# A change to a kernel

A Trainium2 kernel in Tile. Each change is traced through the code before it is run; then its result is given, and at the end why.

## The inputs

From the reference program:

~~~python
D_MODEL = 1024
BATCH = 1
SEQ = 1024
DEPTH = 1
GRID_W = 64
ATT_HEADS = 8
ATT_KV_HEADS = 2
ATT_HEAD_DIM = 64
ATT_WIDTH = ATT_HEADS * ATT_HEAD_DIM
ATT_KV_WIDTH = ATT_KV_HEADS * ATT_HEAD_DIM
ROPE_AXIS_DIM = ATT_HEAD_DIM // 2
ROPE_THETA = 10000.0
Q_BLOCK = 128
HG_HEADS = 4
HG_F_DIM = 128
HG_I_DIM = 128
HG_F_WIDTH = HG_HEADS * HG_F_DIM
HG_WIDTH = HG_HEADS * HG_I_DIM
HG_CHUNK = 64
MIN_FORGET = 1e-6
N_BRANCHES = 2
N_EXPERTS = 16
EC_CAPACITY_FACTOR = 2
EXPERT_FF = 2048
NORM_EPS = 1e-6
IN_SPLITS = (ATT_WIDTH, ATT_KV_WIDTH, ATT_KV_WIDTH,
             HG_F_WIDTH, HG_F_WIDTH, HG_F_WIDTH,
             HG_WIDTH, HG_WIDTH,
             N_BRANCHES * D_MODEL)
IN_WIDTH = sum(IN_SPLITS)
kernel_name = "hybrid_gqa_hgrn2_ecmoe_encoder"
_drawn_inputs = setup_inputs
def setup_inputs(seed: int = 0) -> dict:
    key = jax.random.key(seed)
    ks = jax.random.split(key, 20)
    L, D = DEPTH, D_MODEL
    f32 = jnp.float32
    def nrm(k, shape, fan_in, scale=1.0):
        return jax.random.normal(k, shape, f32) * (scale * fan_in ** -0.5)
    def gain(k, shape):
        return 1.0 + 0.02 * jax.random.normal(k, shape, f32)
    return {
        "x": jax.random.normal(ks[0], (BATCH, SEQ, D), f32),
        "c": jax.random.normal(ks[1], (BATCH, D), f32),
        "ada_w": nrm(ks[2], (L, D, 6 * D), D, 0.5),
        "ada_b": 0.02 * jax.random.normal(ks[3], (L, 6 * D), f32),
        "norm_mix_w": gain(ks[4], (L, D)),
        "norm_ffn_w": gain(ks[5], (L, D)),
        "w_in": nrm(ks[6], (L, D, IN_WIDTH), D),
        "q_norm_w": gain(ks[7], (L, ATT_HEAD_DIM)),
        "k_norm_w": gain(ks[8], (L, ATT_HEAD_DIM)),
        "hg_lower_bounds": jax.random.normal(ks[9], (L, 2, HG_F_WIDTH), f32),
        "hg_norm_w": gain(ks[10], (L, HG_I_DIM)),
        "w_branch_att": nrm(ks[11], (L, ATT_WIDTH, D), ATT_WIDTH),
        "w_branch_hg": nrm(ks[12], (L, HG_WIDTH, D), HG_WIDTH),
        "w_out": nrm(ks[13], (L, D, D), D),
        "w_router": nrm(ks[14], (L, D, N_EXPERTS), D),
        "w_exp_gate": nrm(ks[15], (L, N_EXPERTS, D, EXPERT_FF), D),
        "w_exp_up": nrm(ks[16], (L, N_EXPERTS, D, EXPERT_FF), D),
        "w_exp_down": nrm(ks[17], (L, N_EXPERTS, EXPERT_FF, D), EXPERT_FF),
    }
def setup_inputs(seed=0):
    import zlib
    import numpy as np
    out = dict(_drawn_inputs(seed))
    spreads = {}
    factors = {'ada_b': 4.483,
     'norm_mix_w': 8.0,
     'norm_ffn_w': 8.0,
     'q_norm_w': 8.0,
     'k_norm_w': 8.0,
     'hg_norm_w': 8.0}
    for name, (base, spread) in spreads.items():
        noise = np.random.default_rng([zlib.crc32(name.encode()), seed]).standard_normal(out[name].shape)
        drawn = base * np.exp(spread * noise) if base else spread * noise
        out[name] = __import__('jax').numpy.asarray(drawn.astype(out[name].dtype))
    for name, factor in factors.items():
        out[name] = (out[name] * factor).astype(out[name].dtype)
    return out
~~~

## The kernel

This version passes the check below. Parts that the changes do not touch are left out, as marked.

~~~python
from contextlib import ExitStack, contextmanager
import numpy as np
import concourse.bass as bass
import concourse.tile as tile
from concourse import mybir
from concourse._compat import with_exitstack
F32 = mybir.dt.float32
F32R = mybir.dt.float32r
BF16 = mybir.dt.bfloat16
I32 = mybir.dt.int32
U32 = mybir.dt.uint32
U8 = mybir.dt.uint8
AF = mybir.ActivationFunctionType
ALU = mybir.AluOpType
AX = mybir.AxisListType
PSUM = bass.MemoryType.PSUM
DRAM = bass.MemoryType.DRAM
P = 128
D = 1024
S = 1024
KT = D // P
NT = S // P
HD = 64
FF = 2048
NE = 16
CAP = 128
EPS = 1e-6
# ... lines 28 to 31 left out
def trunk(ctx, tc, t, out, dbg=None):
# ... lines 33 to 45 left out
    def load(dst, src):
        return nc.sync.dma_start(dst, src)
    def store(dst, src):
        return nc.gpsimd.dma_start(dst, src)
    const = ctx.enter_context(tc.tile_pool(name="const", bufs=1))
    dram = ctx.enter_context(tc.tile_pool(name="dram", bufs=1, space=DRAM))
    hpool = ctx.enter_context(tc.tile_pool(name="hpool", bufs=1))
    mix = ctx.enter_context(ExitStack())
    wst = mix.enter_context(tc.tile_pool(name="wst", bufs=1))
# ... lines 55 to 59 left out
    def in_order(*engines):
# ... lines 61 to 64 left out
        prev = {}
        for i in traced[start:]:
            if i.engine in engines:
                if i.engine in prev:
                    tc.add_manual_dep(i, prev[i.engine].name,
                                      mybir.DependencyInfo(mybir.DependencyClass.NoSync, mybir.DependencyReason.DATA))
                prev[i.engine] = i
    def split(src, hi, lo, eng=None):
        first = nc.scalar.copy(hi, src)
        (eng or nc.vector).tensor_tensor(lo, src, hi.bitcast(F32), ALU.subtract)
        return first
    WB = dict(wr=3, wh=4, wl=4)
    def wraw(srcs, kk):
        n = 1024 // kk
        raw = wst.tile([P, kk, n], F32, name="wr", bufs=WB["wr"])
# ... lines 80 to 86 left out
    def wunit(srcs, kk, gain=None):
        return wparts(wraw(srcs, kk), kk, gain)
    def wparts(raw, kk, gain=None):
# ... lines 90 to 92 left out
        hi = wst.tile([P, kk, n], F32R, name="wh", bufs=WB["wh"])
        lo = wst.tile([P, kk, n], F32R, name="wl", bufs=WB["wl"])
        split(raw, hi, lo)
        return hi, lo
    def wcols(w, c0, n, k0=0, kk=KT):
        return w[k0 * P:(k0 + kk) * P, c0:c0 + n].rearrange("(k p) n -> p k n", p=P)
    ident = const.tile([P, P], F32, name="ident")
# ... lines 100 to 102 left out
    mhalf = const.tile([P, 8], F32, name="mhalf")
    nc.gpsimd.memset(mhalf, -0.5)
    def rsqrt(dst, ss, n, scale):
        nc.gpsimd.tensor_scalar(dst, ss, scale, EPS, op0=ALU.mult, op1=ALU.add)
        return nc.gpsimd.tensor_tensor(dst, dst, mhalf[:, :n], ALU.pow)
# ... lines 108 to 116 left out
    def h4(name, shape, dt=F32R):
        return hpool.tile(shape, dt, name=name, tag="H", bufs=16)
    ahead = [h4("ahead", [P, 2, 512], F32) for _ in range(KT)]
    hTh = [[h4("hTh", [P, 2, 512]) for _ in range(4)]]
    hTl = [[h4("hTl", [P, 2, 512]) for _ in range(4)]]
    def xT(parts, n, k):
        return parts[n][k // 2][:, k % 2]
    psA_cm = tc.tile_pool(name="psA", bufs=1, space=PSUM)
    psA = psA_cm.__enter__()
    def ps_g():
        return psA.tile([P, 512], F32, name="g", bufs=2)
    def ps_s():
        return psA.tile([P, 512], F32, name="s", bufs=3)
    def ps_t():
        return psA.tile([P, 512], F32, name="t", bufs=2)
    def ps_o():
        return psA.tile([P, 512], F32, name="o", bufs=1)
    att1_cm = tc.tile_pool(name="att1", bufs=1)
# ... lines 135 to 141 stand in the diff
    def gemm_tok(cb, us, part=range(NT // 2)):
        for i2 in part:
            p = ps_g()
            for r in range(2):
                i = 2 * i2 + r
                n, q = divmod(i, 4)
                for k in range(KT):
                    wh, wl = us[k // 4]
                    xh = xT(hTh, n, k)[:, q * P:(q + 1) * P]
                    xl = xT(hTl, n, k)[:, q * P:(q + 1) * P]
                    o = p[:, r * 256:(r + 1) * 256]
                    nc.tensor.matmul(o, xh, wh[:, k % 4], start=k == 0, stop=False)
                    nc.tensor.matmul(o, xh, wl[:, k % 4], start=False, stop=False)
                    nc.tensor.matmul(o, xl, wh[:, k % 4], start=False, stop=k == KT - 1)
            cb(i2, p.rearrange("p (r n) -> p r n", r=2))
    def gemm_feat(c0, cb):
        wh, wl = wunit([wcols(w_in, c0, P)], KT)
        for n in range(2):
            p = ps_g()
            for k in range(KT):
                nc.tensor.matmul(p, wh[:, k], xT(hTh, n, k), start=k == 0, stop=False)
                nc.tensor.matmul(p, wh[:, k], xT(hTl, n, k), start=False, stop=False)
# ... lines 164 to 169 stand in the diff
    d_sg = dram.tile([2 * D, S], F32, name="d_sg")
    d_oa = dram.tile([512, S], F32, name="d_oa")
    d_oh = dram.tile([512, S], F32, name="d_oh")
    d_mod = dram.tile([6, D], F32, name="d_mod")
    def stage(eng, p, dst, func=AF.Copy):
        s = stg.tile(list(p.shape), F32, name="stg", tag="stg", bufs=2)
        if eng is nc.scalar:
            nc.scalar.activation(s, p, func)
        else:
            nc.vector.tensor_copy(s, p)
        store(dst, s)
    def pair(dst, i2):
        return dst[i2 * 256:(i2 + 1) * 256].rearrange("(r p) n -> p r n", p=P)
    def rope(src, i, nh, j):
        st = att1.tile([P, 2, nh], F32, name="rst", bufs=2)
        sq = att1.tile([P, nh, HD], F32, name="rsq", tag="ra", bufs=2)
        sv = src.rearrange("p (h d) -> p h d", h=nh)
        nc.scalar.activation(sq, sv, AF.Square)
        nc.vector.tensor_reduce(st[:, 0], sq, AX.X, ALU.add)
        rsqrt(st[:, 1], st[:, 0], nh, 1.0 / HD)
        a = att1.tile([P, nh, HD], F32, name="ra", tag="ra", bufs=2)
        b = att1.tile([P, nh, HD], F32, name="rb", bufs=2)
        nc.vector.tensor_tensor(a, sv, rt[:, j, 0, i:i + 1].to_broadcast([P, nh, HD]), ALU.mult)
        s5 = src.rearrange("p (h a e d) -> p h a e d", h=nh, a=2, e=2)
        b5 = b.rearrange("p h (a e d) -> p h a e d", a=2, e=2)
        t5 = rt[:, j, 1, i:i + 1].rearrange("p o (a e d) -> p o a e d", a=2, e=2)
        for e in range(2):
            nc.vector.tensor_tensor(b5[:, :, :, e], s5[:, :, :, 1 - e],
                                    t5[:, :, :, e].to_broadcast([P, nh, 2, 16]), ALU.mult)
        nc.vector.tensor_tensor(a, a, b, ALU.add)
        nc.vector.tensor_tensor(b, a, st[:, 1].to_broadcast([P, nh, HD]) if False else
                                st[:, 1].unsqueeze(2).to_broadcast([P, nh, HD]), ALU.mult)
        return b
    def on_q1(i, p):
        stage(nc.scalar, p, d_q1[i * P:(i + 1) * P])
    def on_kv(i, p):
        b = rope(p[:, 0:P], i, 2, 1)
        kk = att1.tile([P, 2, 2, HD], F32R, name="kk", tag="qs", bufs=2)
        ll = att1.tile([P, 2, HD], F32R, name="ll", bufs=2)
        for e in range(2):
            nc.scalar.copy(kk[:, :, e], b)
        nc.vector.tensor_tensor(ll, b, kk[:, :, 0].bitcast(F32), ALU.subtract)
        q = ps_t()
        for g in range(2):
# ... lines 214 to 220 stand in the diff
    with tc.tile_pool(name="start", bufs=1) as sp:
        rows = sp.tile([P, P], F32, name="rows")
        nc.vector.memset(rows, 0.0)
        for o, n, src in ((nb + 16, 8, t["c"].rearrange("l (r p) -> (l r) p", p=P)),
                          (0, nb, t["ada_b"].rearrange("l (r p) -> (l r) p", p=P)),
                          (nb, 8, t["norm_mix_w"].rearrange("l (r p) -> (l r) p", p=P)),
                          (nb + 8, 8, t["norm_ffn_w"].rearrange("l (r p) -> (l r) p", p=P)),
                          (nb + 24, 8, t["hg_lower_bounds"].rearrange("l b (r p) -> (l b r) p", p=P))):
            nc.scalar.dma_start(rows[o:o + n], src)
        cs = sp.tile([P, 3, NT + 1, 16], F32, name="cs")
        nc.scalar.dma_start(cs, t["rope"])
        qw = sp.tile([P, 2, HD], F32, name="qw")
        nc.scalar.dma_start(qw[:, 0], t["q_norm_w"].to_broadcast([P, HD]))
        nc.scalar.dma_start(qw[:, 1], t["k_norm_w"].to_broadcast([P, HD]))
        p = ps_t()
        nc.tensor.transpose(p[:, :P], rows, ident)
        nc.vector.tensor_copy(cols, p[:, :P])
        xs = {}
        def x_load(i):
            xt = sp.tile([P, D], F32, name="xt", bufs=4)
            load(xt, x[i * P:(i + 1) * P])
# ... lines 242 to 248 stand in the diff
            nc.vector.tensor_scalar(xt, xt, st[:, 1:2], None, op0=ALU.mult)
        def x_turn(i, half):
            xt = xs[i]
            p = ps_s()
            for j in range(4):
                k = half * 4 + j
                nc.tensor.transpose(p[:, j * P:(j + 1) * P], xt[:, k * P:(k + 1) * P], ident)
# ... lines 256 to 259 left out
        park = [att1.tile([P, 2, 512], F32, name="park", tag="qT", bufs=4) for _ in range(2)]
        def x_park(i, p):
            for g in range(2):
                nc.scalar.copy(park[g][:, :, i * P:(i + 1) * P], p[:, 2 * g:2 * g + 2])
        def x_mod(i, half, p=None, eng=None):
            hf = sp.tile([P, 4, P], F32, name="hf", bufs=4)
            for j in range(4):
                k = half * 4 + j
                src = park[j // 2][:, j % 2, i * P:(i + 1) * P] if p is None else p[:, j]
# ... lines 269 to 275 left out
        accs = [sp.tile([P, 2, 512], F32, name="acc", bufs=2) for _ in range(2)]
# ... lines 277 to 281 left out
        def ada_acc(half, k):
            acc, a = accs[half], ada[half, k]
# ... lines 284 to 304 left out
        def first(i, p, ks):
            n, q = divmod(i, 4)
            for k in ks:
                wh, wl = fw[k // 2]
                xh = xT(hTh, n, k)[:, q * P:(q + 1) * P]
                xl = xT(hTl, n, k)[:, q * P:(q + 1) * P]
# ... lines 311 to 329 left out
        with in_order(*ORD):
# ... lines 331 to 389 left out
            for j in range(2):
                for a in range(2):
                    for e in range(2):
# ... lines 393 to 399 left out
                        nc.gpsimd.tensor_tensor(rt[:, j, 0, :, o:o + 16], tab(0), wgt(e), ALU.mult)
                        nc.gpsimd.tensor_tensor(rt[:, j, 1, :, o:o + 16], tab(1 + e), wgt(1 - e), ALU.mult)
            lraw = cols[:, nb + 24:nb + 32]
            sm = sp.tile([P, 3, 8], F32, name="sm")
            nc.vector.tensor_tensor(sm[:, 0], lraw, lraw, ALU.subtract)
            nc.scalar.activation(sm[:, 0], sm[:, 0], AF.Exp)
            nc.vector.reciprocal(sm[:, 1], sm[:, 0])
            nc.vector.tensor_tensor(sm[:, 2], sm[:, 0], sm[:, 1], ALU.mult)
            nc.vector.tensor_tensor(lb, sm[:, 2], sm[:, 2], ALU.subtract)
            nc.vector.tensor_scalar(omlb, lb, -1.0, 1.0, op0=ALU.mult, op1=ALU.add)
        for i in range(4):
            first_out(i, fp[i])
        for i in range(4, NT):
            with tc.issue_after(xm[XM[i - 4]].ins):
                x_norm(i)
            for half in range(2):
                x_mod(i, half, x_turn(i, half))
        for i in range(4, NT):
            p = ps_g()
            first(i, p, range(KT))
# ... lines 420 to 430 stand in the diff
        for h in range(4):
            nc.scalar.copy(qT[h][:, i * P:(i + 1) * P], q[:, h * P:(h + 1) * P])
# ... lines 433 to 507 stand in the diff
    def gemm_z(h):
        for j in range(3):
            r0 = (3 * h + j) * P
            gemm_feat(zcols[j] + h * P,
                      lambda n, p, r0=r0: stage(nc.scalar, p, d_zq[r0:r0 + P, n * 512:(n + 1) * 512]))
    def gemm_hi(o):
        gemm_tok(lambda i2, p: stage(nc.scalar, p, pair(d_hi[:, o:o + 256], i2)), wtok(C_HI + o))
    def gemm_hg(o):
        gemm_tok(lambda i2, p: stage(nc.scalar, p, pair(d_hg[:, o:o + 256], i2)), wtok(C_HG + o))
    with tc.tile_pool(name="hg", bufs=1) as hp:
        masks = hp.tile([P, 6, 4, P], U8, name="masks")
        m32 = hp.tile([P, 6, P], I32, name="m32", tag="tmp", bufs=1)
        load(m32, t["masks"])
        for c in range(4):
            nc.vector.tensor_copy(masks[:, :, c], m32)
        hgw = hp.tile([P, P], F32, name="hgw")
        load(hgw, t["hg_norm_w"].to_broadcast([P, P]))
        def tl(name, shape=None, bufs=1):
            return hp.tile(shape or [P, S], F32, name=name, bufs=bufs)
# ... lines 527 to 530 left out
        def scores(q, f, k, A):
# ... lines 532 to 534 left out
            for li, L in enumerate(LEVELS):
                km = tl("km", bufs=2)
                nc.scalar.copy(km.rearrange("p (b h l) -> p b h l", h=2, l=L), diag(k, L))
                for g in range(2):
                    s = ps_s()
                    for c in range(4):
                        sl = slice((g * 4 + c) * P, (g * 4 + c + 1) * P)
# ... lines 542 to 545 left out
                    else:
                        for b in range(P // L):
                            j0, i0 = b * L, (b ^ 1) * L
# ... lines 549 to 560 left out
        def states(h, d, k, T, v):
            St = tl(f"S{d}", [P, NT, P])
            order = list(range(NT)) if d == 0 else list(range(NT - 1, -1, -1))
            prev = None
            for g in (range(2) if d == 0 else (1, 0)):
# ... lines 566 to 572 left out
                for c in (range(4) if d == 0 else range(3, -1, -1)):
# ... lines 574 to 583 left out
                    prev = nx
            return St
        def head1(h):
# ... lines 587 to 609 left out
            for g in range(2):
                sl = slice(g * 512, (g + 1) * 512)
# ... lines 612 to 621 left out
            for g in range(2):
                po = ps_o()
                for c in range(4):
                    cc = 4 * g + c
                    w = po[:, c * P:(c + 1) * P]
                    sl = slice(cc * P, (cc + 1) * P)
# ... lines 628 to 634 left out
        def head2(h, o):
# ... lines 636 to 642 left out
            st = tl("st", [P, 2, NT], 2)
# ... lines 644 to 676 left out
    with tc.tile_pool(name="mg", bufs=1) as mp:
        def mod_row(j, fin):
            acc = mp.tile([P, D], F32, name="acc")
            for k in range(KT):
                a = wst.tile([P, D], F32, name="wr", bufs=WB["wr"])
# ... lines 682 to 691 left out
            for n in range(2):
                sl = slice(n * 512, (n + 1) * 512)
# ... lines 694 to 703 left out
        def part(j):
            b, k = divmod(j, 4)
            r = wst.tile([P, S], F32, name="wr", bufs=WB["wr"])
            load(r, (d_oa, d_oh)[b][k * P:(k + 1) * P])
            for z, n in zip(parts[b], ("och", "ocl")):
                z.append(mp.tile([P, S], F32R, name=n, bufs=8))
# ... lines 710 to 713 left out
        for d in range(KT):
            for b in range(2):
                r0 = b * D + d * P
# ... lines 717 to 725 left out
        for dp in range(4):
            wa = wunit([wcols(w_att, dp * 256, 256, 0, 4)], 4)
            wb = wunit([wcols(w_hg, dp * 256, 256, 0, 4)], 4)
            for dd in range(2):
                d = 2 * dp + dd
                for n in range(2):
                    sl = slice(n * 512, (n + 1) * 512)
# ... lines 733 to 735 left out
                    for b, (wh, wl) in enumerate((wa, wb)):
                        hi, lo = parts[b]
                        p = ps_s()
                        for k in range(4):
                            w1 = wh[:, k, dd * P:(dd + 1) * P]
                            w2 = wl[:, k, dd * P:(dd + 1) * P]
                            nc.tensor.matmul(p, w1, hi[k][:, sl], start=k == 0, stop=False)
                            nc.tensor.matmul(p, w1, lo[k][:, sl], start=False, stop=False)
                            nc.tensor.matmul(p, w2, hi[k][:, sl], start=False, stop=k == 3)
                        nc.vector.tensor_tensor(m[:, b], sg[:, b], p, ALU.mult)
                    nc.vector.tensor_tensor(m[:, 0], m[:, 0], m[:, 1], ALU.add)
                    for r in range(4):
                        split(m[:, 0, r * P:(r + 1) * P], mh[4 * n + r][:, d], ml[4 * n + r][:, d])
    tk = ctx.enter_context(tc.tile_pool(name="tk", bufs=1, side="right"))
    idx = tk.tile([P, NE], I32, name="idx")
    tw = tk.tile([P, NE], F32, name="tw")
    EP = 32
    ta = tk.tile([P, NT, EP], F32, name="ta")
    nc.gpsimd.memset(ta, 0.0)
# ... lines 755 to 764 stand in the diff
    nc.vector.tensor_scalar(lower, lowf, 0.0, None, op0=ALU.is_gt)
    onesb = tk.tile([P, P], BF16, name="onesb")
    nc.vector.memset(onesb, 1.0)
    PADS = (1, 2, 4, 1)
    acc8 = [tk.tile([P, 2, n + NT, NE], BF16, name=f"acc{n}_{j}") for j, n in enumerate(PADS)]
    for n, z in zip(PADS, acc8):
        nc.vector.memset(z[:, :, 0:n], 0.0)
    m2 = acc8[0][:, :, 1:]
    tq = tk.tile([P, NT, NE, 5], BF16, name="tq")
# ... lines 774 to 781 stand in the diff
            sl = slice(8 * j, 8 * j + 8)
            nc.vector.max(v[:, sl], w)
# ... lines 784 to 792 stand in the diff
            n *= 2
            st = n // 4
# ... lines 795 to 816 stand in the diff
        load(wr, w_rt.rearrange("(k p) e -> p k e", p=P))
        mc = mp.tile([2 * KT, P], F32, name="mc")
        load(mc, d_mod[3:5].rearrange("j (k p) -> (j k) p", p=P))
        p = ps_t()
        nc.tensor.transpose(p[:, :2 * KT], mc, ident[:2 * KT, :2 * KT])
        nc.scalar.copy(mcT, p[:, :2 * KT])
# ... lines 823 to 833 stand in the diff
                    k = 4 * g + c
                    nc.tensor.transpose(p[:, c * P:(c + 1) * P], xa[:, k * P:(k + 1) * P], ident)
                nc.scalar.copy(hT[:, 4 * g:4 * g + 4], p.rearrange("p (c n) -> p c n", c=4))
            p = ps_o()
            for k in range(KT):
                nc.tensor.matmul(p[:, :NE], hT[:, k], wr[:, k], start=k == 0, stop=k == KT - 1)
            return p[:, :NE]
        def route(i):
            st = mp.tile([P, 8], F32, name="st", bufs=2)
# ... lines 843 to 864 stand in the diff
            for i in range(NT):
                p = ps_g()
                o = p[:, :n]
                for k in range(KT):
                    wh, wl = us[k // kk]
                    xh, xl = mh[i][:, k], ml[i][:, k]
                    nc.tensor.matmul(o, xh, wh[:, k % kk], start=k == 0, stop=False)
                    nc.tensor.matmul(o, xh, wl[:, k % kk], start=False, stop=False)
                    nc.tensor.matmul(o, xl, wh[:, k % kk], start=False, stop=k == KT - 1)
# ... lines 874 to 888 stand in the diff
    nc.tensor.transpose(p[:, :EP], th[0:EP, 0:1].to_broadcast([EP, P]), ident[:EP, :EP])
    av = ta[:, :, :NE]
    tb = p[:, None, :NE].to_broadcast([P, NT, NE])
    nc.vector.tensor_tensor(m2[:, 0], av, tb, ALU.is_gt)
    nc.vector.tensor_tensor(m2[:, 1], av, tb, ALU.is_equal)
    for j in range(3):
        w = 1 << j
        nc.vector.tensor_tensor(acc8[j + 1][:, :, PADS[j + 1]:], acc8[j][:, :, w:], acc8[j][:, :, :NT], ALU.add)
    pre = acc8[3]
    nc.vector.tensor_tensor(pre[:, 1, 0:NT], pre[:, 1, 0:NT], pre[:, 0, NT:NT + 1].to_broadcast([P, NT, NE]), ALU.add)
    pp = ps_t()
    nc.tensor.matmul(pp[:, :2 * NT * NE], lower, m2, start=True, stop=False)
# ... lines 901 to 911 stand in the diff
        return
    ex = ctx.enter_context(tc.tile_pool(name="ex", bufs=1))
    g2b = ex.tile([P, D], F32, name="g2b")
    load(g2b, d_mod[5:6].to_broadcast([P, D]))
    psE = ctx.enter_context(tc.tile_pool(name="psE", bufs=1, space=PSUM))
    wg_, wu_, wd_ = (t[n].rearrange("l e a b -> (l e) a b") for n in ("w_exp_gate", "w_exp_up", "w_exp_down"))
    NR = ER + 16 + E3
    cnt = [0]
    held, ahead = [], []
    def eunit(src):
        shape = [P] + list(src.shape)[1:]
        j = cnt[0] if cnt[0] < NR else cnt[0] - len(ahead)
        c = j % NR
        if NR <= cnt[0] < NR + len(ahead):
            raw = ahead[cnt[0] - NR]
# ... lines 927 to 933 stand in the diff
            load(raw, src)
        cnt[0] += 1
# ... lines 936 to 962 stand in the diff
        nc.vector.tensor_tensor(oh, slots[:, None, :].to_broadcast([P, NT, P]),
                                slot[:, :, e:e + 1].to_broadcast([P, NT, P]), ALU.is_equal)
        pi = psE.tile([P, 512], F32, name="tp", bufs=2)
        for i in range(NT):
            nc.tensor.matmul(pi[:, 0:5], oh[:, i], tq[:, i, e], start=i == 0, stop=i == NT - 1)
        fr = ex.tile([P, 1], F32, name="fr", bufs=2)
        nc.vector.tensor_reduce(fr, pi[:, 3:5], AX.X, ALU.add)
        held.append(nc.vector.tensor_copy(idx[:, e:e + 1], fr).ins)
        nc.vector.tensor_reduce(tw[:, e:e + 1], pi[:, 0:3], AX.X, ALU.add)
        xg = ex.tile([P, D], F32, name="xg", tag="xg", bufs=2)
# ... lines 973 to 975 left out
    def down(e, f, hT, py):
        hh, hl = hT
        for kk in range(4):
            wh, wl = eunit(dunit(e, (f * 4 + kk) * P))
            for n in range(2):
                sl = slice(n * 512, (n + 1) * 512)
                nc.tensor.matmul(py[:, n], hh[:, kk], wh[:, 0, sl], start=f == 0 and kk == 0, stop=False)
# ... lines 983 to 989 stand in the diff
            nc.gpsimd.indirect_dma_start(out=out, out_offset=bass.IndirectOffsetOnAxis(ap=idx[:, e:e + 1], axis=0),
                                         in_=ye, in_offset=None, compute_op=ALU.add)
    def gunit(e, w, f, k0):
# ... lines 993 to 1001 stand in the diff
        xparts = trans(pick(0), KT, "x")
    pending = None
    for e in range(NE):
        xh, xl = xparts
        py = psE.tile([P, 2, 512], F32, name="py", bufs=1) if e == 0 else None
        for f in range(4):
            if f == 1 and e + 1 < NE:
                xg = pick(e + 1)
            if f == 3 and e + 1 < NE:
                xparts = trans(xg, KT, "x")
            pp = []
            for w in (wg_, wu_):
                p = psE.tile([P, 512], F32, name="pg", bufs=4)
                for k0 in range(0, KT, 2):
                    wh, wl = eunit(gunit(e, w, f, k0))
# ... lines 1017 to 1025 left out
            hT = trans(hd, 4, "h")
# ... lines 1027 to 1029 left out
                py = psE.tile([P, 2, 512], F32, name="py", bufs=1)
# ... lines 1031 to 1033 left out
def constants():
# ... lines 1035 to 1042 left out
    rope = np.concatenate([tab[:, :, 0].reshape(3, NT, P, 16), tab[:, :P, 1].reshape(3, 1, P, 16)], axis=1)
# ... lines 1044 to 1065 left out
~~~

## The check

Each version is built for the chip and then run in the instruction-level simulator with its race detector on. The run must end, and the outputs must be finite and agree with the reference within bounds. A version can fail by a data race, a semaphore race, a deadlock, NaN or inf, wrong values, a read of memory that it has not written, or a refusal by the build. The simulator fills memory that was never written with NaN and refuses most reads of bytes that still belong to an earlier tile. Tile gives a tile its slot at its first write; tiles of one tag take their slots in the order in which the code first writes them, while other ready work may be reordered; a deadlock over slots is found when the kernel is built.

## Change 1, to the kernel above

~~~diff
--- before.py
+++ after.py
@@ -135,7 +135,10 @@
     att1 = att1_cm.__enter__()
     rt = att1.tile([P, 2, 2, NT, HD], F32, name="rt")
     kT = att1.tile([P, 2, S], F32R, name="kT")
-    kl = att1.tile([P, S], F32R, name="kl")
+    kl = att1.tile([HD + 1, 2, S], F32R, name="kl")
+    nc.vector.memset(kl[HD:HD + 1].bitcast(F32), 1.0)
+    onesr = att1.tile([P, HD], F32R, name="onesr")
+    nc.vector.memset(onesr.bitcast(F32), 1.0)
     vv = att1.tile([P, NT, 2, P], F32R, name="vv")
     def wtok(c0):
         return [wunit([wcols(w_in, c0, 256, k0, 4)], 4) for k0 in (0, 4)]
@@ -164,6 +167,7 @@
                 nc.tensor.matmul(p, wl[:, k], xT(hTh, n, k), start=False, stop=k == KT - 1)
             cb(n, p)
     d_q1 = dram.tile([S, 256], F32, name="d_q1")
+    d_mx = dram.tile([8, S], F32, name="d_mx")
     d_zq = dram.tile([12 * P, S], F32, name="d_zq")
     d_hi = dram.tile([S, 512], F32, name="d_hi")
     d_hg = dram.tile([S, 512], F32, name="d_hg")
@@ -214,7 +218,8 @@
             nc.tensor.transpose(q[:, g * P:(g + 1) * P], kk[:, g].bitcast(F32), ident)
         nc.tensor.transpose(q[:, 2 * P:3 * P], ll.bitcast(F32), ident)
         nc.scalar.copy(kT[:, :, i * P:(i + 1) * P], q[:, 0:2 * P].rearrange("p (g n) -> p g n", g=2))
-        nc.scalar.copy(kl[:, i * P:(i + 1) * P], q[:, 2 * P:3 * P])
+        for g in range(2):
+            nc.scalar.copy(kl[0:HD, g, i * P:(i + 1) * P], q[g * HD:(g + 1) * HD, 2 * P:3 * P])
         vs = p[:, P:2 * P].rearrange("p (g d) -> p g d", g=2)
         nc.scalar.copy(vv[:, i, :, 0:HD], vs)
         nc.vector.tensor_tensor(vv[:, i, :, HD:P], vs, vv[:, i, :, 0:HD].bitcast(F32), ALU.subtract)
@@ -242,7 +247,7 @@
             xs[i] = xt
         def x_norm(i):
             xt = xs[i]
-            sq = sp.tile([P, D], BF16, name="sq", bufs=1)
+            sq = att1.tile([P, D], BF16, name="sq", tag="qs", bufs=2)
             st = sp.tile([P, 2], F32, name="st", bufs=2)
             nc.scalar.activation(sq, xt, AF.Square, accum_out=st[:, 0:1])
             rsqrt(st[:, 1:2], st[:, 0:1], 1, 1.0 / D)
@@ -420,11 +425,11 @@
             first_out(i, p)
     def new_q():
         return [att1.tile([P, S], F32R, name="qT", bufs=4) for _ in range(4)]
-    def on_q(g, qT, i, src):
+    def on_q(qT, i, src):
         b = rope(src, i, 4, 0)
         qs = att1.tile([P, 4, 2, HD], F32R, name="qs", tag="qs", bufs=2)
-        nc.scalar.copy(qs[:, :, g], b)
-        nc.vector.tensor_tensor(qs[:, :, 1 - g], b, qs[:, :, g].bitcast(F32), ALU.subtract)
+        nc.scalar.copy(qs[:, :, 0], b)
+        nc.vector.tensor_tensor(qs[:, :, 1], b, qs[:, :, 0].bitcast(F32), ALU.subtract)
         q = ps_t()
         for h in range(4):
             nc.tensor.transpose(q[:, h * P:(h + 1) * P], qs[:, h].bitcast(F32), ident)
@@ -433,75 +438,98 @@
     qT0 = new_q()
     def on_q0(i2, p):
         for r in range(2):
-            on_q(0, qT0, 2 * i2 + r, p[:, r])
+            on_q(qT0, 2 * i2 + r, p[:, r])
     gemm_tok(on_q0, wtok(C_AQ))
     with tc.tile_pool(name="att2", bufs=1) as ap:
-        def attend(g, qT):
-            for hp in range(2):
-                of = ap.tile([P, S], F32, name="of", tag="of", bufs=2)
-                for hh in range(2):
-                    h = 2 * hp + hh
-                    for qp in range(NT // 2):
-                        Pt, rb = [], None
-                        rbp = ap.tile([HD, 256], F32, name="rb", bufs=2)
-                        for r in range(2):
-                            i = 2 * qp + r
-                            pt = ap.tile([P, S], F32, name="pt", bufs=3)
-                            mx = ap.tile([P, 8], F32, name="mx", bufs=3)
-                            ss = []
-                            for n in range(2):
-                                s = ps_s()
-                                nc.tensor.matmul(s, qT[h][:, i * P:(i + 1) * P], kT[:, g, n * 512:(n + 1) * 512],
-                                                 start=True, stop=False)
-                                nc.tensor.matmul(s, qT[h][g * HD:(g + 1) * HD, i * P:(i + 1) * P],
-                                                 kl[g * HD:(g + 1) * HD, n * 512:(n + 1) * 512], start=False, stop=True)
-                                nc.vector.tensor_reduce(mx[:, n:n + 1], s, AX.X, ALU.max)
-                                ss.append(s)
-                            nc.vector.tensor_scalar(mx[:, 2:3], mx[:, 0:1], mx[:, 1:2], -0.125, op0=ALU.max, op1=ALU.mult)
-                            for n in range(2):
-                                nc.scalar.activation(pt[:, n * 512:(n + 1) * 512], ss[n], AF.Exp, bias=mx[:, 2:3],
-                                                     scale=0.125, accum_out=mx[:, 3 + n:4 + n])
-                            nc.vector.tensor_tensor(mx[:, 5:6], mx[:, 3:4], mx[:, 4:5], ALU.add)
-                            nc.vector.reciprocal(mx[:, 6:7], mx[:, 5:6])
-                            Pt.append((pt, mx))
-                        q = ps_t()
-                        for r in range(2):
-                            nc.tensor.transpose(q[0:HD, r * P:(r + 1) * P], Pt[r][1][:, 6:7].to_broadcast([P, HD]), ident)
-                        nc.scalar.copy(rbp, q[0:HD, 0:256])
-                        o = ps_o()
-                        for kh in range(2):
-                            Th = ap.tile([P, 4, 2, P], F32R, name="Th", bufs=2)
-                            Tl = ap.tile([P, 4, 2, P], F32R, name="Tl", bufs=2)
-                            for r in range(2):
-                                q = ps_t()
-                                for k in range(4):
-                                    kk = kh * 4 + k
-                                    nc.tensor.transpose(q[:, k * P:(k + 1) * P], Pt[r][0][:, kk * P:(kk + 1) * P], ident)
-                                qv = q.rearrange("p (k n) -> p k n", k=4)
-                                nc.scalar.copy(Th[:, :, r], qv)
-                                nc.vector.tensor_tensor(Tl[:, :, r], qv, Th[:, :, r].bitcast(F32), ALU.subtract)
-                            for k in range(4):
-                                kk = kh * 4 + k
-                                if kk:
-                                    nc.tensor.matmul(o[0:HD, 0:256], vv[:, kk, g, 0:HD], Tl[:, k].rearrange("p r n -> p (r n)"),
-                                                     start=False, stop=False)
-                                nc.tensor.matmul(o[:, 0:256], vv[:, kk, g], Th[:, k].rearrange("p r n -> p (r n)"),
-                                                 start=kk == 0, stop=kk == KT - 1)
-                                if not kk:
-                                    nc.tensor.matmul(o[0:HD, 0:256], vv[:, kk, g, 0:HD], Tl[:, k].rearrange("p r n -> p (r n)"),
-                                                     start=False, stop=False)
-                        ot = ap.tile([HD, 256], F32, name="ot", bufs=2)
-                        nc.scalar.copy(ot, o[HD:P, 0:256])
-                        nc.vector.tensor_tensor(ot, o[0:HD, 0:256], ot, ALU.add)
-                        nc.vector.tensor_tensor(of[hh * HD:(hh + 1) * HD, qp * 256:(qp + 1) * 256], ot, rbp, ALU.mult)
-                store(d_oa[(2 * g + hp) * P:(2 * g + hp + 1) * P], of)
-        attend(0, qT0)
-        qT1 = new_q()
-        for i in range(NT):
-            qr = att1.tile([P, 256], F32, name="qr", bufs=1)
-            load(qr, d_q1[i * P:(i + 1) * P])
-            on_q(1, qT1, i, qr)
-        attend(1, qT1)
+        def shift(j, g, q):
+            mx = ap.tile([P, NT, 2], F32, name="mx", bufs=2)
+            qm = ap.tile([HD + 1, S], F32R, name="qm", bufs=2)
+            nc.gpsimd.tensor_copy(qm[0:HD], q[0:HD])
+            yield qm
+            for i in range(NT):
+                for n in range(2):
+                    s = ps_t()
+                    nc.tensor.matmul(s, q[:, i * P:(i + 1) * P], kT[:, g, n * 512:(n + 1) * 512], start=True, stop=True)
+                    nc.vector.tensor_reduce(mx[:, i, n:n + 1], s, AX.X, ALU.max)
+                    yield
+            m1 = ap.tile([P, NT], F32, name="m1", bufs=2)
+            nc.vector.tensor_reduce(m1, mx, AX.X, ALU.max)
+            p = ps_t()
+            nc.tensor.transpose(p[0:NT, 0:P], m1, ident)
+            mr = ap.tile([NT, P], F32R, name="mr", bufs=2)
+            nc.scalar.mul(mr, p[0:NT, 0:P], -1.0)
+            store(d_mx[j:j + 1].rearrange("o (i n) -> (o i) n", n=P), mr.bitcast(F32))
+            load(qm[HD:HD + 1].bitcast(F32), d_mx[j:j + 1])
+            yield
+        def attend(g, q, qm, r0):
+            for n in range(2):
+                sl = slice(n * 512, (n + 1) * 512)
+                o = ps_o()
+                acc, prev = None, []
+                def values(k, Th, Tl):
+                    lo = lambda: nc.tensor.matmul(o[0:HD], vv[:, k, g, 0:HD], Tl, start=False, stop=False)
+                    if k:
+                        lo()
+                    nc.tensor.matmul(o, vv[:, k, g], Th, start=k == 0, stop=k == KT - 1)
+                    if not k:
+                        lo()
+                for k in range(KT):
+                    s = ps_s()
+                    nc.tensor.matmul(s, kT[:, g, k * P:(k + 1) * P], q[:, sl], start=True, stop=False)
+                    nc.tensor.matmul(s, kl[:, g, k * P:(k + 1) * P], qm[:, sl], start=False, stop=True)
+                    E = ap.tile([P, 512], F32, name="E", bufs=3)
+                    nc.scalar.activation(E, s, AF.Exp, scale=0.125)
+                    Th = ap.tile([P, 512], F32R, name="Th", bufs=3)
+                    Tl = ap.tile([P, 512], F32R, name="Tl", bufs=3)
+                    split(E, Th, Tl)
+                    if acc is None:
+                        acc = E
+                    else:
+                        a = ap.tile([P, 512], F32, name="sum", bufs=2)
+                        nc.gpsimd.tensor_tensor(a, acc, E, ALU.add)
+                        acc = a
+                    prev.append((k, Th, Tl))
+                    if k >= LAG:
+                        values(*prev.pop(0))
+                    yield
+                while prev:
+                    values(*prev.pop(0))
+                ah = ap.tile([P, 512], F32R, name="ah", tag="Th", bufs=3)
+                al = ap.tile([P, 512], F32R, name="al", tag="Tl", bufs=3)
+                split(acc, ah, al, nc.gpsimd)
+                t = ps_t()
+                nc.tensor.matmul(t[0:HD], onesr, ah, start=True, stop=False)
+                nc.tensor.matmul(t[0:HD], onesr, al, start=False, stop=True)
+                ot = ap.tile([HD, 512], F32, name="ot", bufs=2)
+                nc.scalar.copy(ot, o[HD:P])
+                nc.vector.tensor_tensor(ot, o[0:HD], ot, ALU.add)
+                rc = ap.tile([P, 512], F32, name="rc", tag="sum", bufs=2)[0:HD]
+                nc.vector.reciprocal(rc, t[0:HD])
+                nc.vector.tensor_tensor(ot, ot, rc, ALU.mult)
+                store(d_oa[r0:r0 + HD, sl], ot)
+        LAG = 1
+        heads = [(0, h) for h in range(4)] + [(1, h) for h in range(4)]
+        qTs = {0: qT0}
+        def start(j):
+            g, h = heads[j]
+            if g not in qTs:
+                qTs[g] = new_q()
+                for i in range(NT):
+                    qr = att1.tile([P, 256], F32, name="qr", bufs=1)
+                    load(qr, d_q1[i * P:(i + 1) * P])
+                    on_q(qTs[g], i, qr)
+            it = shift(j, g, qTs[g][h])
+            return next(it), it
+        qm, it = start(0)
+        for _ in it:
+            pass
+        for j, (g, h) in enumerate(heads):
+            nxt = start(j + 1) if j + 1 < len(heads) else (None, iter(()))
+            for _ in attend(g, qTs[g][h], qm, (4 * g + h) * HD):
+                next(nxt[1], None)
+            for _ in nxt[1]:
+                pass
+            qm = nxt[0]
     att1_cm.__exit__(None, None, None)
     dbg_out("oa", d_oa)
     zcols = [C_HQ, C_ZF, C_ZB]
@@ -755,10 +783,10 @@
     iop = tk.tile([P, 1], F32, name="iop")
     nc.gpsimd.iota(iop, pattern=[[1, 1]], base=0, channel_multiplier=1, allow_small_or_imprecise_dtypes=True)
     mcT = tk.tile([P, 2 * KT], F32, name="mcT")
-    slots = tk.tile([P, P], F32, name="slots")
+    slots = tk.tile([P, P], BF16, name="slots")
     nc.gpsimd.iota(slots, pattern=[[1, P]], base=0, channel_multiplier=0, allow_small_or_imprecise_dtypes=True)
     def k8(name, shape=None, bufs=1):
-        return tk.tile(shape or [P, P], F32, name=name, bufs=bufs)
+        return (ex1 if name in ("w8c", "v8c", "m8c", "r8c") else tk).tile(shape or [P, P], F32, name=name, bufs=bufs)
     lowf = k8("w8", [P, P], 2)
     nc.gpsimd.iota(lowf, pattern=[[1, P]], base=0, channel_multiplier=-1, allow_small_or_imprecise_dtypes=True)
     lower = tk.tile([P, P], BF16, name="lowb")
@@ -774,8 +802,8 @@
     nc.vector.tensor_copy(tq[:, :, :, 3], iop[:, 0:1].unsqueeze(2).to_broadcast([P, NT, NE]))
     for i in range(NT):
         nc.vector.memset(tq[:, i, :, 4], float(P * i))
-    def sort8(i0, n):
-        w, v = k8("w8", [P, n * EP], 2), k8("v8", [P, n * EP], 2)
+    def sort8(i0, n, s=""):
+        w, v = k8("w8" + s, [P, n * EP], 2), k8("v8" + s, [P, n * EP], 2)
         nc.vector.transpose(w, ta[:, i0:i0 + n].rearrange("p i e -> p (i e)"))
         c = n * EP // 8
         for j in range(c):
@@ -784,9 +812,9 @@
             if j + 1 < c:
                 nc.vector.match_replace(w, v[:, sl], w, -1.0)
         return v
-    def merge8(a, b, r, final=False):
+    def merge8(a, b, r, final=False, s=""):
         n = a.shape[1]
-        m = k8("m8", bufs=2)
+        m = k8("m8" + s, bufs=2)
         nc.vector.tensor_tensor(m[:r, :n], a, b[:, ::-1], ALU.max)
         if n < CAP:
             nc.vector.tensor_tensor(m[:r, n:2 * n], a, b[:, ::-1], ALU.min)
@@ -795,22 +823,24 @@
         else:
             st = n // 2
         while st and not final:
-            o = k8("r8", bufs=4) if st == 1 else k8("m8", bufs=2)
+            o = k8("r8" + s, bufs=2 if s else 3) if st == 1 else k8("m8" + s, bufs=2)
             mv, ov = (z[:r, :n].rearrange("p (b h l) -> p b h l", h=2, l=st) for z in (m, o))
             nc.vector.tensor_tensor(ov[:, :, 0], mv[:, :, 0], mv[:, :, 1], ALU.max)
             nc.vector.tensor_tensor(ov[:, :, 1], mv[:, :, 0], mv[:, :, 1], ALU.min)
             m = o
             st //= 2
         return m[:, :n]
-    def tops(i0, n):
-        v = sort8(i0, n)
-        v = merge8(v[0:64], v[64:128], 64)
-        return merge8(v[0:32], v[32:64], 32)[0:32]
+    def tops(i0, n, s=""):
+        v = sort8(i0, n, s)
+        v = merge8(v[0:64], v[64:128], 64, s=s)
+        return merge8(v[0:32], v[32:64], 32, s=s)[0:32]
     best = {}
     ER, E3, EB, YB = 7, 3, 5, 1
+    X2 = dict(er3=E3, ye=YB, xh=2, xl=2)
+    X2_TAGS = ("er3", "er3", "er3", "ye", "xh", "xl", "xh", "xl")
     exr = ctx.enter_context(tc.tile_pool(name="exr", bufs=1, side="right"))
     with tc.tile_pool(name="wo", bufs=1, side="right") as mp:
-        x2 = [mp.tile([P, D], F32, name="x2", bufs=NT) for _ in range(NT)]
+        x2 = [exr.tile([P, D], F32, name="x2", tag=tag, bufs=X2[tag]) for tag in X2_TAGS]
         for i in range(NT):
             load(x2[i], x[i * P:(i + 1) * P])
         wr = mp.tile([P, KT, NE], F32, name="wrt")
@@ -823,11 +853,13 @@
         p = ps_o()
         for k in range(KT):
             nc.tensor.matmul(p[:, :NE], mcT[:, k:k + 1].to_broadcast([P, P]), wr[:, k], start=k == 0, stop=k == KT - 1)
+        scb = mp.tile([P, D], F32, name="scb")
+        load(scb, d_mod[4:5].to_broadcast([P, D]))
         c0 = mp.tile([P, NE], F32, name="c0")
         nc.scalar.copy(c0, p[:, :NE])
         nc.vector.tensor_tensor(wr, wr, mcT[:, KT:].unsqueeze(2).to_broadcast([P, KT, NE]), ALU.mult)
         def logits(xa):
-            hT = mp.tile([P, KT, P], F32, name="hT2", bufs=2)
+            hT = mp.tile([P, KT, P], F32, name="hT2", bufs=1)
             for g in range(2):
                 p = ps_t()
                 for c in range(4):
@@ -843,22 +875,32 @@
             xi = x2[i]
             store(out[i * P:(i + 1) * P], xi)
             h2 = mp.tile([P, D], F32, name="h2", bufs=2)
-            nc.scalar.activation(h2, xi, AF.Square, accum_out=st[:, 0:1])
-            rsqrt(st[:, 1:2], st[:, 0:1], 1, 1.0 / D)
             p = logits(xi)
+            nc.scalar.activation(h2[:, 512:], xi[:, 512:], AF.Square, scale=SQD, accum_out=st[:, 5:6])
+            nc.gpsimd.tensor_scalar(st[:, 1:2], sq8[:, i:i + 1], st[:, 5:6], EPS, op0=ALU.add, op1=ALU.add)
+            nc.gpsimd.tensor_tensor(st[:, 1:2], st[:, 1:2], mhalf[:, 0:1], ALU.pow)
             lg = mp.tile([P, 2, NE], F32, name="lg", bufs=2)
             nc.vector.scalar_tensor_tensor(lg[:, 0], p, st[:, 1:2], c0, op0=ALU.mult, op1=ALU.add)
             nc.vector.tensor_reduce(st[:, 2:3], lg[:, 0], AX.X, ALU.max, negate=True)
-            nc.scalar.activation(lg[:, 1], lg[:, 0], AF.Exp, bias=st[:, 2:3], accum_out=st[:, 3:4])
+            first5.append(nc.scalar.activation(lg[:, 1], lg[:, 0], AF.Exp, bias=st[:, 2:3], accum_out=st[:, 3:4]).ins)
             nc.vector.reciprocal(st[:, 4:5], st[:, 3:4])
             nc.vector.tensor_scalar(ta[:, i, :NE], lg[:, 1], st[:, 4:5], None, op0=ALU.mult)
-            nc.scalar.mul(h2, xi, st[:, 1:2])
+            if i < NT - 2:
+                nc.vector.scalar_tensor_tensor(h2, xi, st[:, 1:2], scb, op0=ALU.mult, op1=ALU.mult)
+            else:
+                nc.scalar.mul(h2, xi, st[:, 1:2])
+                nc.gpsimd.tensor_tensor(h2, h2, scb, ALU.mult)
             store(d_h2[i * P:(i + 1) * P], h2)
             nc.scalar.copy(tq[:, i, :, 0], ta[:, i, :NE])
             r = mp.tile([P, 2, NE], F32, name="rr", bufs=2)
             for j in range(2):
-                nc.gpsimd.tensor_tensor(r[:, j], ta[:, i, :NE] if j == 0 else r[:, 0], tq[:, i, :, j], ALU.subtract)
+                sub = nc.gpsimd.tensor_tensor(r[:, j], ta[:, i, :NE] if j == 0 else r[:, 0], tq[:, i, :, j], ALU.subtract)
                 nc.scalar.copy(tq[:, i, :, j + 1], r[:, j])
+            first5.append(sub.ins)
+        SQD = 1.0 / 32
+        assert SQD * SQD * D == 1
+        first5 = []
+        sq8 = mp.tile([P, NT], F32, name="sq8")
         for c0_, kk in ((0, 4), (256, 4), (512, 2)):
             n = 1024 // kk
             us = [wunit([wcols(w_out, c0_, n, k0, kk)], kk, g1b[:, c0_:c0_ + n]) for k0 in range(0, KT, kk)]
@@ -874,15 +916,20 @@
                 sl = slice(c0_, c0_ + n)
                 with tc.high_priority(400):
                     nc.vector.tensor_tensor(x2[i][:, sl], x2[i][:, sl], o, ALU.add)
+                    if c0_ == 256:
+                        junk = mp.tile([P, 512], F32, name="junk", tag="hT2", bufs=1)
+                        nc.scalar.activation(junk, x2[i][:, :512], AF.Square, scale=SQD, accum_out=sq8[:, i:i + 1])
                     if c0_ == 512:
                         route(i)
                 if c0_ == 512:
-                    if i in (1, 3, 5):
-                        v = tops(i - 1, 2)
-                        best[0] = v if i == 1 else merge8(best[0], v, 32)[0:32]
+                    if i % 2 == 0:
+                        v = tops(i - 1, 2) if i else tops(0, 1)
+                        best[0] = merge8(best[0], v, 32)[0:32] if i else v
         mix.close()
         ex1 = ctx.enter_context(tc.tile_pool(name="ex1", bufs=1))
-    m = merge8(best[0], tops(6, 2), 32, True)
+    with tc.high_priority(60):
+        v = tops(7, 1, "c")
+    m = merge8(best[0], v, 32, True)
     th = k8("th", [P, EP])
     nc.vector.tensor_reduce(th[0:EP, 0:1], m[0:EP], AX.X, ALU.min)
     p = ps_t()
@@ -901,11 +948,12 @@
     nc.tensor.matmul(pp[:, :2 * NT * NE], onesb, pre[:, :, 0:NT], start=False, stop=True)
     pos = pp[:, :2 * NT * NE].rearrange("p (g i e) -> p g i e", g=2, e=NE)
     BIG = 4096.0
-    slot = k8("slot", [P, NT, NE])
-    s1 = k8("s1", [P, NT, NE])
+    slot = ex1.tile([P, NT, NE], BF16, name="slot")
+    s1 = ex1.tile([P, NT, NE], F32, name="s1")
     nc.vector.scalar_tensor_tensor(s1, pos[:, 1], -BIG, m2[:, 1], op0=ALU.add, op1=ALU.mult)
-    nc.vector.scalar_tensor_tensor(slot, pos[:, 0], -BIG, m2[:, 0], op0=ALU.add, op1=ALU.mult)
-    nc.vector.scalar_tensor_tensor(slot, slot, BIG, s1, op0=ALU.add, op1=ALU.add)
+    s0 = ex1.tile([P, NT, NE], F32, name="s0")
+    nc.vector.scalar_tensor_tensor(s0, pos[:, 0], -BIG, m2[:, 0], op0=ALU.add, op1=ALU.mult)
+    nc.vector.scalar_tensor_tensor(slot, s0, BIG, s1, op0=ALU.add, op1=ALU.add)
     psA_cm.__exit__(None, None, None)
     dbg_out("h2", d_h2)
     if stop == "D":
@@ -927,7 +975,7 @@
         elif c < ER:
             raw = exr.tile(shape, F32, name="er", bufs=ER)
         elif c >= ER + 16:
-            raw = ex.tile(shape, F32, name="er3", bufs=E3)
+            raw = exr.tile(shape, F32, name="er3", tag="er3", bufs=E3)
         else:
             raw = h4("er2", shape, F32)
         if not NR <= cnt[0] < NR + len(ahead):
@@ -936,27 +984,31 @@
         hi = ex1.tile(shape, F32R, name="eh", bufs=EB)
         lo = ex1.tile(shape, F32R, name="el", bufs=EB)
         with ExitStack() as es:
-            if cnt[0] <= 24:
+            if cnt[0] <= EB:
+                es.enter_context(tc.issue_after(first5[-2]))
+                es.enter_context(tc.issue_after(first5[-1]))
+            if 3 < cnt[0] <= 24:
                 es.enter_context(tc.issue_after(held[0]))
             if EB < cnt[0] <= 24:
-                es.enter_context(tc.issue_after(held[2]))
-            split(raw, hi, lo)
+                es.enter_context(tc.issue_after(held[8]))
+            split(raw, hi, lo, nc.gpsimd if cnt[0] <= 3 else None)
         return hi, lo
     def trans(src, n, tag):
-        hi = ex.tile([P, n, P], F32R, name=tag + "h", tag=tag + "h", bufs=2)
-        lo = ex.tile([P, n, P], F32R, name=tag + "l", tag=tag + "l", bufs=2)
+        pool = exr if tag == "x" else ex
+        hi = pool.tile([P, n, P], F32R, name=tag + "h", tag=tag + "h", bufs=2)
+        lo = pool.tile([P, n, P], F32R, name=tag + "l", tag=tag + "l", bufs=2)
         for g in range(0, n, 4):
             p = psE.tile([P, 4, P], F32, name="tp", bufs=2)
             for c in range(4):
                 nc.tensor.transpose(p[:, c], src[:, (g + c) * P:(g + c + 1) * P], ident)
             if tag == "x":
-                u = ex.tile([P, 4, P], F32, name="u", bufs=1)
                 for c in range(4):
                     k = g + c
-                    nc.scalar.activation(u[:, c], p[:, c], AF.Identity, bias=mcT[:, k:k + 1],
-                                         scale=mcT[:, KT + k:KT + k + 1])
-                p = u
-            held.append(split(p, hi[:, g:g + 4], lo[:, g:g + 4]).ins)
+                    held.append(nc.scalar.activation(hi[:, k], p[:, c], AF.Identity, bias=mcT[:, k:k + 1], scale=1.0).ins)
+                    nc.vector.scalar_tensor_tensor(lo[:, k], p[:, c], mcT[:, k:k + 1], hi[:, k].bitcast(F32),
+                                                   op0=ALU.add, op1=ALU.subtract)
+            else:
+                split(p, hi[:, g:g + 4], lo[:, g:g + 4])
         return hi, lo
     def pick(e):
         oh = ex.tile([P, NT, P], BF16, name="oh", bufs=1)
@@ -983,7 +1035,7 @@
                 nc.tensor.matmul(py[:, n], hh[:, kk], wl[:, 0, sl], start=False, stop=False)
                 nc.tensor.matmul(py[:, n], hl[:, kk], wh[:, 0, sl], start=False, stop=f == 3 and kk == 3)
         if f == 3:
-            ye = ex.tile([P, D], F32, name="ye", tag="ye", bufs=YB)
+            ye = exr.tile([P, D], F32, name="ye", tag="ye", bufs=YB)
             for n in range(2):
                 sl = slice(n * 512, (n + 1) * 512)
                 nc.vector.scalar_tensor_tensor(ye[:, sl], py[:, n], tw[:, e:e + 1], g2b[:, sl], op0=ALU.mult, op1=ALU.mult)
@@ -993,9 +1045,9 @@
         return w[e, k0 * P:(k0 + 2) * P, f * 512:(f + 1) * 512].rearrange("(k p) n -> p k n", p=P)
     def dunit(e, r0):
         return wd_[e, r0:r0 + P].rearrange("(k p) n -> p k n", p=P)
-    for tag, n, src in (("xh", 2, gunit(0, wu_, 2, 4)), ("xl", 2, gunit(0, wu_, 2, 6)), ("ye", YB, dunit(0, 4 * P)),
+    for tag, n, src in (("ye", YB, gunit(0, wu_, 2, 4)), ("xh", 2, gunit(0, wu_, 2, 6)), ("xl", 2, dunit(0, 4 * P)),
                         ("xg", 2, dunit(0, 5 * P))):
-        a = ex.tile([P] + list(src.shape)[1:], F32, name="ahead", tag=tag, bufs=n)
+        a = (exr if tag in X2 else ex).tile([P] + list(src.shape)[1:], F32, name="ahead", tag=tag, bufs=n)
         load(a, src)
         ahead.append(a)
     with tc.high_priority(300):
~~~

### Trace

**Step 1, inventory in diff order.**
- att1: `kl` becomes `[65, 2, S]` F32R, row 64 set to 1.0; new `onesr` `[P, 64]`.
- DRAM `d_mx` `[8, S]`.
- `on_kv`: two scalar copies into `kl[0:HD, g]`.
- `x_norm`: `sq` moves to att1 tag "qs" (2 slots).
- `on_q` loses `g`; q hi always lies in rows 0–63, lo in 64–127.
- `attend` is rewritten as a generator, with the generator `shift` and a driver using `start(j)`. Tags: PSUM t (2), s (3), o (1); ap E, Th, Tl (3 each), sum, qm, mx (2 each); att1 qT (4).
- Tail: `slots` and `slot` BF16, `k8` choosing `ex1`, suffixes in the sort helpers, `x2` in exr tags, a split square sum, `scb` scaling h2, `first5`.
- Sorting regrouped: tops of token tiles 0, 1–2, 3–4, 5–6, then 7.
- Experts: changed `issue_after` edges, `trans` writing hi/lo straight from PSUM, tiles moved to exr.

**Step 2, the score algebra.** `kk` holds b twice, so `kT` rows 0–63 and 64–127 are both k hi; q rows are hi then lo. `matmul(s, kT[:, g, ...], q[:, sl])` gives kh·(qh+ql). The second matmul contracts 65 rows: kl·qh plus 1·qm[64]. Who writes `qm[64]`? `load(qm[HD:HD + 1].bitcast(F32), d_mx[j:j + 1])`, and rows 0–63 come from `nc.gpsimd.tensor_copy(qm[0:HD], q[0:HD])`. Row 64 of `kl` comes from the memset. All 65 rows have a writer.

Could Exp overflow? The subtracted value is the maximum of kh·q, without the small kl·qh term, and any rounding of it is common to numerator and sum for a column. The exponent stays near zero at most. No fault in the arithmetic.

**Step 3, shapes in `shift`.** `mx` `[P, 8, 2]` reduces to `m1` `[P, 8]`; the transpose writes `p[0:8, 0:128]`; `mr` is `[8, 128]`; the DRAM row of 1024 is viewed as 8 × 128. These agree. In `shift` and `attend` GpSimd's compute reads only `q`, `acc`, `E`, `ah`, all in SBUF, so its ban on PSUM is respected. Each vector op in the normalisation has at most one PSUM input (`o[0:HD]` with `ot`; `t[0:HD]` alone).

**Step 4, the "qs" tag.** `sq`, `kk` and `qs` share two slots. `sq` has no reader besides its own write; `kk` is read by the vector subtract and the transposes traced in the same `on_kv`. An `x_norm(4)` waiting for an earlier `kk` waits only on work traced before it. No cycle appears here in the printed lines.

**Step 5, one attend pass.** With LAG 1, trip k=0 queues, k=1 runs `values(0)`, k=7 runs `values(6)`, and the `while` runs `values(7)`. Th never needs more than three slots; `ah` and `al` come after Th7 and Tl7. Sum tiles run a1…a7 and then `rc`, which takes a6's slot. E0 is released by a1. A single pass can therefore finish, provided `t = ps_t()` gets a bank.

**Step 6, the driver, first trips.** `start(0)` uses `qT0`. At j=0, 1, 2, `start(j+1)` finds g=0 in `qTs` and only makes a shift on the existing q. `qm` has two slots: attend(j) holds one and shift(j+1) the other. No trouble.

**Step 7, the driver at j=3.** `heads[4]` is `(1, 0)`. The line `nxt = start(j + 1)` is traced before attend(0, qT0[3], …). Inside, `qTs[g] = new_q()` asks for four more `qT` tiles from a tag with `bufs=4`, and the eight `on_q` calls write all of them.

Is there room? `park` shares the tag but belongs to the start phase. `qT0[0]`, `qT0[1]`, `qT0[2]` are finished after attend(2), giving three slots. The fourth belongs to `qT0[3]`, whose last readers are the score matmuls `q[:, sl]` of attend for j=3, traced after these `on_q` calls. The old code called `attend(0, qT0)` in full before `new_q()`, so that wait pointed backwards.

**Step 8, can reordering save it?** The first write of `qT1[3]`, `nc.scalar.copy(qT[h]...)` at i=0, h=3, must wait until attend(3) has run both n=0 and n=1. Attend's ready work may be placed ahead, so the question is whether all of attend(3) is independent of the blocked `on_q`.

PSUM tag t has two slots. `on_q` i=0 holds one: its fourth copy is blocked, and that copy reads `q`. `on_q` i=1 holds the other, its h=3 copy targeting the same slotless tile. `on_q` i=2 needs a third t tile and cannot get one; i=3…7 and shift(4)'s tiles follow it.

Attend(3) at the end of n=0 does `t = ps_t()`. Tiles of one tag are first written in code order, so this `t` stands behind the tiles of `on_q` i=2…7 and cannot be written.

**Step 9, does n=1 need that `t`?** The n=0 bank `o` is released by the `ot` copy and add, which do not need `t`, so n=1 may begin. `rc` is written by `reciprocal(rc, t[0:HD])` and stays blocked; it precedes n=1's a1 in tag "sum", so a1 is blocked. Th/Tl tiles for n=1 also run short, because `ah` and `al` are held until the `t` matmuls read them.

Without a1, E0 and E1 are not released; E2 takes the third slot, and E3 has none. Then scores k=3, 4, 5 fill the three s banks, and k=6 and k=7 have no bank. Those are reads of `qT0[3]`, so its slot is never released.

The cycle is: qT1[3] write → release of qT0[3] → n=1 score k=6 → an s bank → E3 → a1 → rc → t → on_q i=2's PSUM tile → release of on_q i=0's tile → the qT1[3] write. No order of ready work breaks it, since each edge is a slot, tag-order or data dependence.

**Step 10, the tail.** `first5` and `sq8` are set before the loop that calls `route`; `ex1` exists before `tops(7, 1, "c")`. One-tile sorts give 32 columns, then 64, then 128, matching `best[0]`. `held` gets one entry from `pick(0)` and eight from `trans`, so `held[8]` exists. BF16 `slot` need only be exact below 128. In the regrouped sort each token tile is covered once. The SBUF total cannot be formed with pools left out; the att2 tiles shrink from about 40 KiB to about 34 KiB against `kl`'s extra 4 KiB.

**Step 11, weighing.** The certain fault is the four-slot `qT` tag, overlapped across head groups at j=3. It closes a slot cycle on every schedule, and slot deadlocks are found when the kernel is built, before any value is computed. No refusal over operands was found in the printed lines. The forecast is a deadlock.

Verdict before the run: it deadlocks (chance of passing: 5 in 100).

### Result

The version deadlocked.

~~~text
DeadlockException: Deadlock detected!
Tile qT_2353 (needed by I-2380, InstTensorCopy from kernel.py::437) is waiting for a slot of tag 'qT' (without tag= or offset=, a tile's tag is its name) of pool 'att1' (bufs=4); all of that tag's slots are held by qT_1000, qT_2350, qT_2351, qT_2352.
Tile t_2426 (needed by I-2427, InstMatmult from kernel.py::435) is waiting for a slot of tag 't' (without tag= or offset=, a tile's tag is its name) of pool 'psA' (bufs=2); all of that tag's slots are held by t_2372, t_2399.
Tile qs_2477 (needed by I-2478, InstTensorCopy from kernel.py::431) is waiting for a slot of tag 'qs' (without tag= or offset=, a tile's tag is its name) of pool 'att1' (bufs=2); all of that tag's slots are held by qs_2423, qs_2450.
Tile qr_2543 (needed by I-2544, InstDMACopy from kernel.py::47) is waiting for a slot of tag 'qr' (without tag= or offset=, a tile's tag is its name) of pool 'att1' (bufs=1); all of that tag's slots are held by qr_2516.
Tile rb_2525 (needed by I-2527, InstTensorTensor from kernel.py::201) is waiting for a slot of tag 'rb' (without tag= or offset=, a tile's tag is its name) of pool 'att1' (bufs=2); all of that tag's slots are held by rb_2471, rb_2498.
Tile E_2762 (needed by I-2763, InstActivation from kernel.py::481) is waiting for a slot of tag 'E' (without tag= or offset=, a tile's tag is its name) of pool 'att2' (bufs=3); all of that tag's slots are held by E_2718, E_2730, E_2746.
Tile s_2807 (needed by I-2808, InstMatmult from kernel.py::478) is waiting for a slot of tag 's' (without tag= or offset=, a tile's tag is its name) of pool 'psA' (bufs=3); all of that tag's slots are held by s_2759, s_2775, s_2791.
Tile wr_7277 (needed by I-7278, InstDMACopy from kernel.py::47) is waiting for a slot of tag 'wr' (without tag= or offset=, a tile's tag is its name) of pool 'wst' (bufs=3); all of that tag's slots are held by wr_7268, wr_7271, wr_7274.
[cut]
~~~

## Trying a fix

Steps 7 to 9 found it. qT_2353 is qT1[3], and qT_1000 is qT0[3]; t_2372 and t_2399 hold both t slots, E_2762 and s_2807 are stuck in head 3. The printed message is cut. A repair must trace `new_q()` after head 3's attend; a fifth slot costs 4 KiB.

~~~diff
--- before.py
+++ after.py
@@ -525,9 +525,14 @@
             pass
         for j, (g, h) in enumerate(heads):
-            nxt = start(j + 1) if j + 1 < len(heads) else (None, iter(()))
+            ready = j + 1 < len(heads) and heads[j + 1][0] in qTs
+            nxt = start(j + 1) if ready else (None, iter(()))
             for _ in attend(g, qTs[g][h], qm, (4 * g + h) * HD):
                 next(nxt[1], None)
             for _ in nxt[1]:
                 pass
+            if j + 1 < len(heads) and not ready:
+                nxt = start(j + 1)
+                for _ in nxt[1]:
+                    pass
             qm = nxt[0]
     att1_cm.__exit__(None, None, None)
~~~

At j=3 `ready` is false, so the four new qT tiles and shift(4) are traced after the last reads of qT0[3], and every slot wait points backwards. The other seven shifts keep their place, and no tile is added. What remains is what the deadlock may have hidden: operand checks and the rebuilt tail. The tag orders printed there close no cycle, so a pass is more likely than not. Chance of passing: 77 in 100.

The patched version passed the check.

The pass confirms that the qT overlap was the fault and that the tail hides no second fault from the check; the patched version was not run on a chip. The patch cures it. It gives up tracing the second group's `on_q` calls ahead of head 3's attend, and interleaving shift(4) with that attend's trips. "A repair must trace `new_q()` after head 3's attend" is false: a fifth slot breaks the cycle too, though its space is untested.

## Why change 1 failed

The rule that decides the case comes from the check's text: tiles of one tag are first written in code order, and other ready work may move only within that. A tile whose slot is released by reads traced later is safe only if those reads can issue without anything queued behind it. Here they could not. Before the change, `attend(0, qT0)` was traced in full before `qT1 = new_q()`, so that wait pointed backwards.

On a chip. The build stops while the instructions are being ordered, so no program exists and nothing reaches a chip.

The trace in hindsight. Steps 7 to 9 decided it.

Step 9, "Th/Tl tiles for n=1 also run short", is false: `ah` leaves two of three slots, and `values(0)` frees Th0 before Th2. The chain does not need that sentence.

Step 10, "to about 34 KiB", is low: qm 8, E, Th and Tl 6 each, sum 4, ot 4 and mr 1 make 35 KiB plus small tiles. The deadlock left the numerics open; the patched version fits and agrees with the reference within the check's bounds.

To carry over. When a change prepares the next group's tiles ahead of the current group's last use, count that tag's slots against reads traced later. Then follow every shared tag, here `t`, `sum`, `E` and `s`, to see whether the late reads can still issue.
